# A change to a kernel

A Trainium2 kernel in Tile. Each change is traced through the code before it is run; then its result is given, and at the end why.

## The inputs

From the reference program:

~~~python
D_MODEL = 1024
BATCH = 1
SEQ = 1024
DEPTH = 1
PLE_DIM = 256
ATTN_HEADS = 8
ATTN_KV_HEADS = 2
ATTN_HEAD_DIM = 64
ATTN_GROUPS = ATTN_HEADS // ATTN_KV_HEADS
WINDOW = 128
ATTN_BLOCK = 128
ROPE_THETA = 10000.0
DN_HEADS = 4
DN_HEAD_DIM = 128
DN_CONV = 4
DN_CHUNK = 64
D_FF = 4 * D_MODEL
EPS = 1e-6
ATTN_Q = ATTN_HEADS * ATTN_HEAD_DIM
ATTN_KV = ATTN_KV_HEADS * ATTN_HEAD_DIM
DN_W = DN_HEADS * DN_HEAD_DIM
MIX_WIDTH = ATTN_Q + DN_W
SPLIT_SIZES = (ATTN_Q, ATTN_KV, ATTN_KV, DN_W, DN_W, DN_W, DN_W, DN_HEADS, DN_HEADS)
D_IN = sum(SPLIT_SIZES)
CONV_CH = 3 * DN_W
D_MIX = D_MODEL
POOL_WINDOWS = (2, 4, 8, 16)
POOL_GROUPS = len(POOL_WINDOWS)
POOL_CH = 64
POOL_WIDTH = POOL_GROUPS * POOL_CH
MAX_WIN = max(POOL_WINDOWS)
HGRN_WIDTH = D_MIX - POOL_WIDTH
HGRN_HEAD_DIM = 128
HGRN_HEADS = HGRN_WIDTH // HGRN_HEAD_DIM
CHUNK = 64
D_FF_2 = 4 * D_MODEL
RMS_EPS = 1e-5
IN_WIDTH = POOL_WIDTH + 4 * HGRN_WIDTH
_drawn_inputs = setup_inputs
def setup_inputs(seed=0):
    out = dict(first_inputs(seed))
    for name, value in second_inputs(seed + 1).items():
        if name != "x":
            out[name + "_2"] = value
    return out
def setup_inputs(seed=0):
    import zlib
    import numpy as np
    out = dict(_drawn_inputs(seed))
    spreads = {}
    factors = {'norm_mix': 3.431,
     'dn_norm': 5.731,
     'sinks': 64.0,
     'norm_mlp': 8.507,
     'norm_ple': 200.0,
     'p': 6.068,
     'w_ple_gate': 8.0,
     'w_ple_proj': 6.09}
    for name, (base, spread) in spreads.items():
        noise = np.random.default_rng([zlib.crc32(name.encode()), seed]).standard_normal(out[name].shape)
        drawn = base * np.exp(spread * noise) if base else spread * noise
        out[name] = __import__('jax').numpy.asarray(drawn.astype(out[name].dtype))
    for name, factor in factors.items():
        out[name] = (out[name] * factor).astype(out[name].dtype)
    return out
~~~

## The kernel

This version passes the check below. Parts that the changes do not touch are left out, as marked.

~~~python
import numpy as np
from contextlib import ExitStack
import concourse.bass as bass
import concourse.tile as tile
from concourse import mybir
from concourse._compat import with_exitstack
F32 = mybir.dt.float32
F32R = mybir.dt.float32r
I32 = mybir.dt.int32
ACTF = mybir.ActivationFunctionType
ALU = mybir.AluOpType
AX = mybir.AxisListType
S = 1024
D = 1024
KD = D // 128
H = 512
NC = S // 128
COLS = {}
_n = 0
for _name, _w in [
    ("norm_mix", 8), ("norm_mlp", 8), ("norm_ple", 8), ("norm_final", 8), ("norm_mix_2", 8),
    ("norm_mlp_2", 8), ("final_2", 8), ("conv", 48), ("dn_norm", 1), ("hgrn_g", 6), ("lb", 6),
    ("pool_scale", 2), ("a_log", 4), ("dt_bias", 4), ("sinks", 8), ("pool_inv", 2),
# ... lines 24 to 28 left out
_n = 0
for _name, _w in [
    ("ident", 128), ("ones", 128), ("triu", 128), ("slow", 128), ("perm", 128), ("masks", 7 * 128),
    ("amask", 256), ("sel", 8), ("pool_first", 32),
]:
    CC[_name] = (_n, _n + _w)
    _n += _w
NCONST = _n
TAPS = None
@with_exitstack
def block_kernel(ctx: ExitStack, tc: tile.TileContext, A):
    nc = tc.nc
    V, SC, G, PE = nc.vector, nc.scalar, nc.gpsimd, nc.tensor
    const = ctx.enter_context(tc.tile_pool(name="const", bufs=1))
# ... lines 43 to 50 stand in the diff
    def tl(pool, tag, bufs, w=H, dt=F32):
        return pool.tile([128, w], dt, tag=tag, name=tag, bufs=bufs)
    def tt(tag):
        return tl(pt, tag, TBUFS[tag])
    def tu():
        return pu.tile([128, H], F32R, tag="u", name="u")
    def mmps():
        return psm.tile([128, H], F32, tag="m", name="m")
    def axps():
        return psx.tile([128, H], F32, tag="x", name="x")
    def sm(w, tag):
        return tl(pt, tag, 3, w)
    def tap(name, t):
        if TAPS is not None and name in TAPS:
            nc.sync.dma_start(out=TAPS[name], in_=t)
    smalls = const.tile([128, NSMALL], F32, name="smalls")
    nc.scalar.dma_start(out=smalls, in_=A["smalls"])
    consts = const.tile([128, NCONST], F32, name="consts")
    nc.scalar.dma_start(out=consts, in_=A["consts"])
    def small(name, i=0, n=1):
        a = COLS[name][0] + i
        return smalls[:, a:a + n]
    def cst(name):
        a, b = CC[name]
        return consts[:, a:b]
    ident, ones, triu, slow = cst("ident"), cst("ones"), cst("triu"), cst("slow")
    def mask(l):
        return cst("masks")[:, l * 128:(l + 1) * 128]
    def b4(ap, n=4):
        return ap.unsqueeze(1).to_broadcast([128, n, 128])
    def g4(t, n=4):
        return t.rearrange("p (a b) -> p a b", a=n)
    def col4(ap3):
        return ap3.to_broadcast([128, ap3.shape[1], 128])
    def hs(h):
        return slice(h * H, (h + 1) * H)
    def cs(c):
        return slice(c * 128, (c + 1) * 128)
    def split(src, hi, lo):
        SC.copy(hi, src)
        V.tensor_tensor(lo, src, hi.bitcast(F32), ALU.subtract)
    def load_w(src):
        raw = tl(pw, "wr", 2, 1024)
        nc.sync.dma_start(out=raw, in_=src)
        hi, lo = tl(pw, "wh", 3, 1024, F32R), tl(pw, "wl", 3, 1024, F32R)
        split(raw, hi, lo)
        return hi, lo
    def acc(ps, w, off, x):
        whi, wlo = w
        for k, (xh, xl) in enumerate(x):
            s = slice(off + k * 128, off + (k + 1) * 128)
# ... lines 102 to 104 left out
    def rsqrt(v, r, a):
        V.tensor_scalar(r.bitcast(I32), v.bitcast(I32), 1, None, ALU.arith_shift_right)
        V.tensor_scalar(r.bitcast(I32), r.bitcast(I32), -1.0, float(0x5F3759DF), ALU.mult, ALU.add)
        for _ in range(3):
            V.tensor_tensor(a, r, r, ALU.mult)
            V.scalar_tensor_tensor(a, v, -0.5, a, ALU.mult, ALU.mult)
            V.scalar_tensor_tensor(r, a, 1.5, r, ALU.add, ALU.mult)
        return r
    def rms(x, eps):
        a = tt("ac")
        SC.activation(a, x[0], ACTF.Square)
        for k in range(1, KD):
            sq = tt("sq")
            SC.activation(sq, x[k], ACTF.Square)
            V.tensor_tensor(a, a, sq, ALU.add)
        ps = axps()
        for c in range(4):
            PE.matmul(ps[:, c:c + 1], a[:, cs(c)], ones[:, 0:1], start=True, stop=True)
# ... lines 123 to 129 stand in the diff
        return ps
    def normed(x, gname, eps):
        r = rms(x, eps)
        u = []
        for k in range(KD):
            f = tt("f")
            V.scalar_tensor_tensor(f, x[k], small(gname, k), r, ALU.mult, ALU.mult)
            hi, lo = tu(), tu()
# ... lines 138 to 144 stand in the diff
                for j, w in enumerate(ws):
# ... lines 146 to 151 stand in the diff
        if direct:
            hi, lo = tu(), tu()
            split(f, hi, lo)
            mix["u"][h, i] = (hi, lo)
        else:
            nc.scalar.dma_start(out=mix["d"][cs(i), hs(h)], in_=f)
    def mix_in(mix, h):
        x = []
        for i in range(KD):
            if (h, i) not in mix["u"]:
                f = tt("f")
                nc.scalar.dma_start(out=f, in_=mix["d"][cs(i), hs(h)])
                hi, lo = tu(), tu()
                split(f, hi, lo)
# ... lines 166 to 175 stand in the diff
            V.tensor_tensor(v, v, row, ALU.mult)
        V.tensor_scalar(v, v, 1.0 / 128, eps, ALU.mult, ALU.add)
        rsqrt(v, r, a)
# ... lines 179 to 188 stand in the diff
    u = []
    with scope("x0") as px:
        for h in range(2):
            x = []
            for k in range(KD):
                t = tl(px, "x", 16)
                nc.sync.dma_start(out=t, in_=A["xT"][cs(k), hs(h)])
                x.append(t)
            u.append(normed(x, "norm_mix", 1e-6))
    e1 = ctx.enter_context(ExitStack())
    p1 = e1.enter_context(scope("p1"))
    rawba = const.tile([128, 64], F32, name="rawba")
    nc.scalar.dma_start(out=rawba, in_=A["w_ba"])
    wba = tl(pw, "wh", 3, 1024, F32R)
    V.memset(wba.bitcast(F32), 0.0)
    w3 = wba.rearrange("p (k c) -> p k c", k=KD)
    r3 = rawba.rearrange("p (k c) -> p k c", k=KD)
    SC.copy(w3[:, :, 0:8], r3)
    V.tensor_tensor(w3[:, :, 8:16], r3, w3[:, :, 0:8].bitcast(F32), ALU.subtract)
    baF = tl(p1, "y", 9)
    baT = axps()
    for h in range(2):
        ps = mmps()
        for k in range(KD):
            PE.matmul(ps, wba[:, cs(k)], u[h][k][0], start=(k == 0), stop=False)
            PE.matmul(ps, wba[:, cs(k)], u[h][k][1], start=False, stop=(k == KD - 1))
        SC.copy(baF[0:16, :], ps[0:16, :])
        for c in range(4):
            o = (4 * h + c) * 8
            PE.matmul(baT[:, o:o + 8], baF[0:16, cs(c)], cst("sel")[0:16, :], start=True, stop=True)
    ba = const.tile([128, 64], F32, name="ba")
    V.tensor_copy(ba, baT[:, 0:64])
    ba3 = ba.rearrange("p (c x) -> p c x", c=NC)
    def c3(name, w=32):
        t = const.tile([128, w], F32, name=name)
        return t, t.rearrange("p (c x) -> p c x", x=4)
    beta, beta3 = c3("beta")
    tmp, tmp3 = c3("tmp")
    SC.activation(beta3, ba3[:, :, 0:4], ACTF.Sigmoid)
    xa, xa3 = c3("xa")
    V.tensor_tensor(xa3, ba3[:, :, 4:8], small("dt_bias", 0, 4).unsqueeze(1).to_broadcast([128, NC, 4]), ALU.add)
    ea = const.tile([128, 4], F32, name="ea")
    SC.activation(ea, small("a_log", 0, 4), ACTF.Exp)
    SC.activation(tmp, xa, ACTF.Abs)
    SC.activation(tmp, tmp, ACTF.Exp, scale=-1.0)
    zz, _ = c3("zz")
    V.tensor_scalar(zz, tmp, 2.0, None, ALU.add)
    V.reciprocal(zz, zz)
    V.tensor_tensor(zz, zz, tmp, ALU.mult)
    z2, _ = c3("z2")
    V.tensor_tensor(z2, zz, zz, ALU.mult)
    V.tensor_scalar(tmp, z2, 1.0 / 17, 1.0 / 15, ALU.mult, ALU.add)
    for i in (13, 11, 9, 7, 5, 3, 1):
        V.tensor_tensor(tmp, tmp, z2, ALU.mult)
        V.tensor_scalar(tmp, tmp, 1.0 / i, None, ALU.add)
    V.scalar_tensor_tensor(tmp, tmp, 2.0, zz, ALU.mult, ALU.mult)
    V.scalar_tensor_tensor(tmp, xa, 0.0, tmp, ALU.max, ALU.add)
    gg, gg3 = c3("gg")
    V.tensor_tensor(gg3, tmp3, ea.unsqueeze(1).to_broadcast([128, NC, 4]), ALU.mult)
    V.tensor_scalar(gg, gg, -1.0, None, ALU.mult)
    ps = axps()
    PE.matmul(ps[:, 0:32], triu, gg, start=True, stop=True)
    PE.matmul(ps[:, 32:64], slow, gg, start=True, stop=True)
    PE.matmul(ps[:, 64:96], ones, gg, start=True, stop=True)
    dec, dec3 = c3("dec", 96)
    SC.activation(dec, ps[:, 0:96], ACTF.Exp)
    eG3, ekd3, dl3 = dec3[:, 0:8], dec3[:, 8:16], dec3[:, 16:24]
    neg, neg3 = c3("neg")
    V.tensor_scalar(neg, dec[:, 0:32], -1.0, None, ALU.mult)
    tap("gg", gg)
    tap("beta", beta)
    def attn_in(pool):
        cosT, sinT = tl(pool, "cos", 1, S), tl(pool, "sin", 1, S)
        nc.scalar.dma_start(out=cosT, in_=A["cos"])
        nc.scalar.dma_start(out=sinT, in_=A["sin"])
# ... lines 264 to 329 stand in the diff
        y = []
        z = tl(p1, "z", 4)
        def ev(i, h, ps):
            if i == 3:
                SC.activation(z, ps, ACTF.Sigmoid)
                V.tensor_tensor(z, ps, z, ALU.mult)
                return
            x = tl(p1, "x", 4, H + 3)
            tail = tails[:, (j * 3 + i) * 3:(j * 3 + i) * 3 + 3]
            SC.copy(x[:, 3:], ps)
            G.tensor_copy(x[:, 0:3], tail)
            if h == 0:
                G.tensor_copy(tail, x[:, H:])
            cw = lambda tp: small("conv", (i * 4 + j) * 4 + tp)
            t = tl(p1, "y", 9)
            SC.activation(t, x[:, 3:], ACTF.Copy, scale=cw(3))
            for s in (1, 2, 3):
                V.scalar_tensor_tensor(t, x[:, 3 - s:3 - s + H], cw(3 - s), t, ALU.mult, ALU.add)
            r = tt("r")
# ... lines 349 to 356 stand in the diff
        c0 = h * 4
        sl = lambda t3: t3[:, c0:c0 + 4, j:j + 1]
        flat = lambda t3: t3[:, c0:c0 + 4, j]
        if j == 0 and h == 0:
            tap("qF", qF)
            tap("kF", kF)
# ... lines 363 to 369 stand in the diff
        n2, rn, w8 = sm(8, "n2"), sm(8, "rn"), sm(8, "w8")
        V.tensor_scalar(n2, ps[:, 0:8], 1e-6, None, ALU.add)
        rsqrt(n2, rn, w8)
        kn, bb, qs = sm(4, "kn"), sm(4, "bb"), sm(4, "qs")
        V.tensor_tensor(kn, n2[:, 4:8], rn[:, 4:8], ALU.mult)
# ... lines 375 to 399 stand in the diff
        L = tl(pool, "L", 2)
        SC.copy(L, ps)
# ... lines 402 to 407 stand in the diff
                PE.transpose(px[:, cs(c)], X[:, cs(c)], ident)
            py = axps()
            for c in range(4):
                PE.matmul(py[:, cs(c)], L[:, cs(c)], X[:, cs(c)], start=True, stop=True)
# ... lines 412 to 427 stand in the diff
        vr = tl(pool, "vr", 1)
        V.tensor_tensor(g4(vr), g4(ps), col4(kn.unsqueeze(2)), ALU.mult)
        ps = axps()
        for c in range(4):
# ... lines 432 to 501 stand in the diff
                if h == 0:
                    hid.append((tl(p2, "hid", 10, S, F32R), tl(p2, "hid", 10, S, F32R)))
                hi, lo = hid[i]
                r = tt("r")
# ... lines 506 to 512 stand in the diff
                for h in range(2):
                    for i in range(2):
                        for m2 in range(2):
                            m = (2 * p + i) * 2 + m2
# ... lines 517 to 527 stand in the diff
            for k in range(2):
                t = tt("f")
                nc.scalar.dma_start(out=t, in_=A["pT"][cs(k), hs(h)])
# ... lines 531 to 537 stand in the diff
            nc.sync.dma_start(out=raw, in_=A["w_proj"][i])
            hi, lo = tl(p2, "hid", 10, S, F32R), tl(p2, "hid", 10, S, F32R)
            split(raw, hi, lo)
            wp.append((hi, lo))
        def ple_ev(i, h, ps):
            r = tt("r")
            SC.activation(r, ps, ACTF.Sigmoid)
            p2_ = axps()
# ... lines 546 to 560 stand in the diff
    V.tensor_tensor(lbm, small("lb", 0, 6), small("lb", 0, 6), ALU.subtract)
    SC.activation(lbm, lbm, ACTF.Exp)
    V.reciprocal(lbs, lbm)
    V.tensor_tensor(lbm, lbm, lbs, ALU.mult)
    V.tensor_tensor(lbs, lbm, lbm, ALU.subtract)
    V.tensor_scalar(lbm, lbs, -1.0, 1.0, ALU.mult, ALU.add)
# ... lines 567 to 577 stand in the diff
            G.tensor_tensor(s[:, 1:], x[i][:, 1:], x[i][:, :S - 1], ALU.add)
            if i == 1:
                s2 = tb()
                G.tensor_copy(s2[:, 0:2], s[:, 0:2])
                G.tensor_tensor(s2[:, 2:], s[:, 2:], s[:, :S - 2], ALU.add)
                s = tb()
                G.tensor_copy(s[:, 0:4], s2[:, 0:4])
                G.tensor_tensor(s[:, 4:], s2[:, 4:], s2[:, :S - 4], ALU.add)
            w = 2 if i == 0 else 8
            s2 = tb()
            G.tensor_copy(s2[0:64, :], s[0:64, :])
            G.tensor_copy(s2[64:128, 0:w], s[64:128, 0:w])
            G.tensor_tensor(s2[64:128, w:], s[64:128, w:], s[64:128, :S - w], ALU.add)
            V.scalar_tensor_tensor(s[:, 16:], s2[:, 16:], small("pool_inv", i), x[i][:, 16:], ALU.mult, ALU.subtract)
# ... lines 592 to 625 stand in the diff
        def scores(mk):
            for h in range(2):
                ps = axps()
# ... lines 629 to 656 stand in the diff
            states = []
            for c in range(4):
                states.append(st)
                new = tl(p3, "S", 6, 128)
                if st is None:
                    V.tensor_copy(new, pk[:, cs(c)])
# ... lines 663 to 699 stand in the diff
    def put(name, v):
        c[: v.shape[0], CC[name][0]:CC[name][0] + v.shape[1]] = v
    put("ident", np.eye(128))
    put("ones", np.ones((128, 128)))
    put("triu", i[:, None] <= i[None, :])
    put("slow", i[:, None] > i[None, :])
    put("perm", (i[:, None] ^ 32) == i[None, :])
    ms = []
    for l in range(7):
        b = 1 << l
        same = (i[:, None] // (2 * b)) == (i[None, :] // (2 * b))
        ms.append(same & ((i[:, None] // b) % 2 == 0) & ((i[None, :] // b) % 2 == 1))
    put("masks", np.concatenate(ms, 1))
    prev = np.where(i[None, :] > i[:, None], 0.0, -1e30)
    cur = np.where(i[None, :] <= i[:, None], 0.0, -1e30)
    put("amask", np.concatenate([prev, cur], 1))
    put("sel", (np.arange(16)[:, None] % 8) == np.arange(8)[None, :])
    first = np.zeros((128, 32))
    for t in range(2):
        for half in range(2):
            win = (2, 4, 8, 16)[2 * t + half]
            first[half * 64:half * 64 + 64, t * 16:(t + 1) * 16] = 1.0 / np.minimum(np.arange(16) + 1, win)
    put("pool_first", first)
    return c
def _rope():
    inv = (1.0 / (np.float32(10000.0) ** (np.arange(32, dtype=np.float32) * np.float32(2.0 / 64)))).astype(np.float32)
    ang = (np.arange(S, dtype=np.float32)[:, None] * inv[None, :]).astype(np.float32).astype(np.float64)
# ... lines 727 to 735 left out
def _arrays(x, p, norm_mix, w_in, conv_w, a_log, dt_bias, dn_norm, sinks, w_o, norm_mlp, w_up, w_down,
            norm_ple, w_ple_gate, w_ple_proj, norm_final, norm_mix_g_2, w_in_2, pool_w_2, pool_scale_2,
            hgrn_lb_logits_2, hgrn_norm_g_2, w_out_2, norm_mlp_g_2, w_up_2, w_down_2, final_norm_g_2):
    a = {}
    a["xT"] = x[0].T
    a["pT"] = p[0, 0].T
# ... lines 742 to 796 left out
~~~

## The check

Each version is built for the chip and then run in the instruction-level simulator with its race detector on. The run must end, and the outputs must be finite and agree with the reference within bounds. A version can fail by a data race, a semaphore race, a deadlock, NaN or inf, wrong values, a read of memory that it has not written, or a refusal by the build. The simulator fills memory that was never written with NaN and refuses most reads of bytes that still belong to an earlier tile. Tile gives a tile its slot at its first write; tiles of one tag take their slots in the order in which the code first writes them, while other ready work may be reordered; a deadlock over slots is found when the kernel is built. The race detector takes semaphore waits and drains, with what follows from them, as order. Queue order serves between TensorE's matmuls and transposes, except in the row-tile case below; on another engine it does not order a compute instruction's write after an earlier compute instruction's read, whatever the distance. It also counts as data races, when nothing orders them, two engines on one PSUM bank and 32-partition quadrant, reads included; two matmuls from different row tiles of one tiling mode into one bank and quadrant; and two Pool instructions in which different Q7 cores both read or both write the same 16 partitions, the cores being counted from each operand's start partition. A wait on an engine's compute instruction covers its earlier compute instructions. Most reads of SBUF or PSUM bytes last written under another tensor's name are refused, padding included.

## Change 1, to the kernel above

~~~diff
--- before.py
+++ after.py
@@ -43,8 +43,8 @@
     pt = ctx.enter_context(tc.tile_pool(name="pt", bufs=2))
     pw = ctx.enter_context(tc.tile_pool(name="pw", bufs=3))
     pu = ctx.enter_context(tc.tile_pool(name="pu", bufs=32))
-    psm = ctx.enter_context(tc.tile_pool(name="psm", bufs=3, space=bass.MemoryType.PSUM))
-    psx = ctx.enter_context(tc.tile_pool(name="psx", bufs=5, space=bass.MemoryType.PSUM))
+    psm = ctx.enter_context(tc.tile_pool(name="psm", bufs=2, space=bass.MemoryType.PSUM))
+    psx = ctx.enter_context(tc.tile_pool(name="psx", bufs=6, space=bass.MemoryType.PSUM))
     dram = ctx.enter_context(tc.tile_pool(name="dram", bufs=1, space=bass.MemoryType.DRAM))
     def scope(name):
         return tc.tile_pool(name=name, bufs=1, reuse_waits="tile")
@@ -123,7 +123,7 @@
         v, r, w = sm(4, "v4"), sm(4, "r4"), sm(4, "a4")
         V.tensor_scalar(v, ps[:, 0:4], 1.0 / D, eps, ALU.mult, ALU.add)
         rsqrt(v, r, w)
-        d = tt("sq")
+        d = tt("ac")
         V.tensor_tensor(g4(d), b4(ident), col4(r.unsqueeze(2)), ALU.mult)
         ps = axps()
         PE.matmul(ps, ones, d, start=True, stop=True)
@@ -138,7 +138,7 @@
             split(f, hi, lo)
             u.append((hi, lo))
         return u
-    def proj(u, srcs, evac, halves=(0, 1)):
+    def proj(u, srcs, evac, halves=(0, 1), between=None):
         for i in range(0, len(srcs), 2):
             ws = [load_w(s) for s in srcs[i:i + 2]]
             for h in halves:
@@ -146,6 +146,30 @@
                     ps = mmps()
                     acc(ps, w, 0, u[h])
                     evac(i + j, h, ps)
+                    yield
+                if between is not None and h == 0 and i + 2 >= len(srcs):
+                    between()
+    def run(*tasks):
+        for t in tasks:
+            for _ in t:
+                pass
+    def weave(tasks, width, fill=None, rate=1.0):
+        tasks, live, due = list(tasks), [], 0.0
+        while tasks or live:
+            while tasks and len(live) < width:
+                live.append(tasks.pop(0))
+                if len(live) > 1:
+                    break
+            for t in list(live):
+                if next(t, "end") == "end":
+                    live.remove(t)
+            due += rate
+            while due >= 1:
+                due -= 1
+                if fill is not None:
+                    next(fill, None)
+        if fill is not None:
+            run(fill)
     def mix_new(name):
         return {"d": dram.tile([D, S], F32, name=name), "u": {}}
     def mix_out(mix, i, h, f, direct):
@@ -166,10 +190,10 @@
                 mix["u"][h, i] = (hi, lo)
             x.append(mix["u"][h, i])
         return x
-    def head_out(o, eps, gcol, gate, mix, i, h, direct, row=None):
-        sq = tt("sq")
+    def head_out(pool, o, eps, gcol, gate, mix, i, h, direct, row=None):
+        sq = tl(pool, "tmp", NTMP)
         SC.activation(sq, o, ACTF.Square)
-        v, r, a = sm(4, "v4"), sm(4, "r4"), sm(4, "a4")
+        v, r, a = sm(4, "hv"), sm(4, "hr"), sm(4, "ha")
         V.tensor_reduce(v, g4(sq), AX.X, ALU.add)
         if row is not None:
             V.tensor_tensor(v, v, row, ALU.mult)
@@ -179,10 +203,11 @@
         if row is not None:
             V.tensor_tensor(r, r, row, ALU.mult)
         G.tensor_tensor(g4(o), g4(o), col4(r.unsqueeze(2)), ALU.mult)
+        yield
         ps = axps()
         for c in range(4):
             PE.transpose(ps[:, cs(c)], o[:, cs(c)], ident)
-        f = tt("f")
+        f = tl(pool, "tmp", NTMP)
         V.scalar_tensor_tensor(f, ps, gcol, gate, ALU.mult, ALU.mult)
         mix_out(mix, i, h, f, direct)
     mix = mix_new("mix1")
@@ -264,66 +289,67 @@
         dst = [tl(pool, f"qk{i}", 1, S) for i in range(5)]
         vT = tl(pool, "vT", 1, S)
         def ev(i, h, ps):
-            x = tt("e")
-            SC.copy(x, ps)
+            x = tl(pool, "e", 1)
+            SC.activation(x, ps, ACTF.Copy, scale=0.125 if i < 4 else 1.0)
+            pp = axps()
             if i < 5:
-                pp = axps()
                 PE.matmul(pp, cst("perm"), x, start=True, stop=True)
                 t = tt("r")
                 V.tensor_tensor(t, pp, sinT[:, hs(h)], ALU.mult)
                 G.tensor_tensor(x, x, cosT[:, hs(h)], ALU.mult)
                 G.tensor_tensor(dst[i][:, hs(h)], x, t, ALU.add)
             else:
-                pp = axps()
                 for c in range(4):
                     PE.transpose(pp[:, cs(c)], x[:, cs(c)], ident)
                 SC.copy(vT[:, hs(h)], pp)
-        proj(u, [A["w_in"][16 + i] for i in range(6)], ev)
-        return dst[:4], dst[4], vT
-    def attn(pool, qr, kr, vT):
-        for n in range(NC):
-            first = n == 0
-            w = 128 if first else 256
-            k0 = n * 128 if first else (n - 1) * 128
-            po = axps()
-            for kv in range(2):
-                r = slice(kv * 64, kv * 64 + 64)
-                e = tl(pool, "prob", 2, 1024)
-                e3 = e[:, :4 * w].rearrange("p (j k) -> p j k", j=4)
-                am = cst("amask")[:, 256 - w:256]
-                for jj in range(2):
-                    ps = axps()
-                    p3 = ps[:, :2 * w].rearrange("p (j k) -> p j k", j=2)
-                    for i in range(2):
-                        PE.matmul(p3[:, i], qr[2 * jj + i][r, cs(n)], kr[r, k0:k0 + w], start=True, stop=True)
-                    V.scalar_tensor_tensor(e3[:, 2 * jj:2 * jj + 2], p3, 0.125,
-                                           am.unsqueeze(1).to_broadcast([128, 2, w]), ALU.mult, ALU.add)
-                m = sm(4, "am")
-                V.tensor_reduce(m, e3, AX.X, ALU.max)
-                sk = small("sinks", kv * 4, 4)
-                V.tensor_tensor(m, m, sk, ALU.max)
-                den = sm(4, "ad")
-                V.tensor_tensor(den, sk, m, ALU.subtract)
-                SC.activation(den, den, ACTF.Exp)
-                V.tensor_scalar(m, m, -1.0, None, ALU.mult)
-                for i in range(4):
-                    SC.activation(e3[:, i], e3[:, i], ACTF.Exp, bias=m[:, i:i + 1])
-                s4 = sm(4, "as")
-                V.tensor_reduce(s4, e3, AX.X, ALU.add)
-                V.tensor_tensor(den, den, s4, ALU.add)
-                V.reciprocal(den, den)
-                G.tensor_tensor(e3, e3, den.unsqueeze(2).to_broadcast([128, 4, w]), ALU.mult)
-                for q in range(w // 128):
-                    pp = axps()
-                    for i in range(4):
-                        PE.transpose(pp[:, cs(i)], e3[:, i, cs(q)], ident)
-                    pT = tt("r")
-                    SC.copy(pT, pp)
-                    b = (k0 // 128 + q) * 128 + kv * 64
-                    PE.matmul(po[r, :], vT[:, b:b + 64], pT, start=(q == 0), stop=(q == w // 128 - 1))
-            f = tt("f")
-            SC.copy(f, po)
-            nc.scalar.dma_start(out=mix["d"][0:512, cs(n)].rearrange("(i p) t -> p i t", p=128), in_=g4(f))
+        return (dst[:4], dst[4], vT), proj(u, [A["w_in"][16 + i] for i in range(6)], ev)
+    def attn(pool, qr, kr, vT, n, kv):
+        w = 128 if n == 0 else 256
+        k0 = n * 128 + 128 - w
+        nb = w // 128
+        r = slice(kv * 64, kv * 64 + 64)
+        am = cst("amask")[:, 256 - w:256].unsqueeze(1).to_broadcast([128, 2, w])
+        po = axps()
+        for jj in range(2):
+            ps = axps()
+            p3 = ps[:, :2 * w].rearrange("p (j k) -> p j k", j=2)
+            for i in range(2):
+                PE.matmul(p3[:, i], qr[2 * jj + i][r, cs(n)], kr[r, k0:k0 + w], start=True, stop=True)
+            e = tl(pool, "prob", 4)
+            e3 = e[:, :2 * w].rearrange("p (j k) -> p j k", j=2)
+            V.tensor_tensor(e3, p3, am, ALU.add)
+            yield
+            m, nm, den, s2 = sm(2, "am"), sm(2, "an"), sm(2, "ad"), sm(2, "as")
+            sk = small("sinks", kv * 4 + 2 * jj, 2)
+            V.tensor_reduce(m, e3, AX.X, ALU.max)
+            V.tensor_tensor(m, m, sk, ALU.max)
+            V.tensor_scalar(nm, m, -1.0, None, ALU.mult)
+            for i in range(2):
+                SC.activation(e3[:, i], e3[:, i], ACTF.Exp, bias=nm[:, i:i + 1], accum_out=s2[:, i:i + 1])
+            V.tensor_tensor(den, sk, m, ALU.subtract)
+            SC.activation(den, den, ACTF.Exp)
+            V.tensor_tensor(den, den, s2, ALU.add)
+            V.reciprocal(den, den)
+            for i in range(2):
+                V.tensor_scalar(e3[:, i], e3[:, i], den[:, i:i + 1], None, ALU.mult)
+            yield
+            pp = axps()
+            for q in range(nb):
+                for i in range(2):
+                    PE.transpose(pp[:, cs(2 * q + i)], e3[:, i, cs(q)], ident)
+            pT = tl(pool, "pT", 2)
+            SC.copy(pT[:, :2 * w], pp[:, :2 * w])
+            yield
+            for q in range(nb):
+                b = k0 + q * 128
+                PE.matmul(po[r, jj * 256:jj * 256 + 256], vT[:, b + kv * 64:b + kv * 64 + 64],
+                          pT[:, q * 256:q * 256 + 256], start=(q == 0), stop=(q == nb - 1))
+        f = tl(pool, "f", 1)
+        SC.copy(f[r, :], po[r, :])
+        nc.scalar.dma_start(
+            out=mix["d"][0:512, cs(n)].rearrange("(i q) t -> q i t", q=128)[r],
+            in_=f[r, :].rearrange("p (i t) -> p i t", i=4),
+        )
     tails = const.tile([128, 36], F32, name="tails")
     V.memset(tails, 0.0)
     def delta_in(j, h):
@@ -349,8 +375,7 @@
             SC.activation(r, t, ACTF.Sigmoid)
             G.tensor_tensor(t, t, r, ALU.mult)
             y.append(t)
-        proj(u, [A["w_in"][4 * j + i] for i in range(4)], ev, (h,))
-        return y, z
+        return (y, z), proj(u, [A["w_in"][4 * j + i] for i in range(4)], ev, (h,))
     states = {}
     def delta(pool, j, h, y, z):
         qF, kF, vF = y
@@ -363,7 +388,7 @@
             tap("vF", vF)
         ps = axps()
         for i in range(2):
-            sq = tt("sq")
+            sq = tl(pool, "tmp", NTMP)
             SC.activation(sq, y[i], ACTF.Square)
             for c in range(4):
                 PE.matmul(ps[:, 4 * i + c:4 * i + c + 1], sq[:, cs(c)], ones[:, 0:1], start=True, stop=True)
@@ -375,25 +400,27 @@
         V.tensor_tensor(bb, rn[:, 4:8], rn[:, 4:8], ALU.mult)
         V.tensor_tensor(bb, bb, flat(beta3), ALU.mult)
         V.tensor_scalar(qs, rn[:, 0:4], 128.0 ** -0.5, None, ALU.mult)
-        gt = tt("e")
+        gt = tl(pool, "tmp", NTMP)
         G.tensor_tensor(g4(gt), b4(triu), col4(sl(gg3)), ALU.mult)
         ps = axps()
         PE.matmul(ps, slow, gt, start=True, stop=True)
         dT = tl(pool, "dT", 1)
         SC.activation(dT, ps, ACTF.Exp)
         G.tensor_tensor(g4(dT), g4(dT), b4(triu), ALU.mult)
-        dB = tl(pool, "dB", 1)
-        G.tensor_tensor(g4(dB), g4(dT), col4(bb.unsqueeze(2)), ALU.mult)
+        yield
         ps = axps()
         for c in range(4):
             PE.matmul(ps[:, cs(c)], kF[:, cs(c)], kF[:, cs(c)], start=True, stop=True)
         U = tl(pool, "U", 1)
-        V.tensor_tensor(U, ps, dB, ALU.mult)
+        for c in range(4):
+            V.scalar_tensor_tensor(U[:, cs(c)], ps[:, cs(c)], bb[:, c:c + 1], dT[:, cs(c)], ALU.mult, ALU.mult)
+        yield
         ps = axps()
         for c in range(4):
             PE.matmul(ps[:, cs(c)], kF[:, cs(c)], qF[:, cs(c)], start=True, stop=True)
         aT = tl(pool, "aT", 2)
         V.tensor_tensor(aT, ps, dT, ALU.mult)
+        yield
         ps = axps()
         for c in range(4):
             PE.transpose(ps[:, cs(c)], U[:, cs(c)], ident)
@@ -402,6 +429,7 @@
         X = tl(pool, "X", 2)
         V.tensor_tensor(g4(X), g4(U), b4(mask(0)), ALU.mult)
         V.tensor_tensor(g4(X), b4(ident), g4(X), ALU.subtract)
+        yield
         for l in range(1, 7):
             px = axps()
             for c in range(4):
@@ -412,16 +440,19 @@
             Y, T = tl(pool, "Y", 2), tl(pool, "T", 2)
             SC.copy(T, px)
             V.tensor_tensor(g4(Y), g4(py), b4(mask(l)), ALU.mult)
+            yield
             pz = axps()
             for c in range(4):
                 PE.matmul(pz[:, cs(c)], T[:, cs(c)], Y[:, cs(c)], start=True, stop=True)
             V.tensor_tensor(X, X, pz, ALU.subtract)
+            yield
         ps = axps()
         for c in range(4):
             PE.transpose(ps[:, cs(c)], kF[:, cs(c)], ident)
         nkg, kd = tl(pool, "nkg", 1), tl(pool, "kd", 2)
         V.tensor_tensor(g4(nkg), g4(ps), col4(sl(neg3)), ALU.mult)
         V.tensor_tensor(g4(kd), g4(ps), col4(sl(ekd3)), ALU.mult)
+        yield
         ps = axps()
         for c in range(4):
             PE.transpose(ps[:, cs(c)], vF[:, cs(c)], ident)
@@ -432,70 +463,74 @@
             PE.matmul(ps[:, cs(c)], nkg[:, cs(c)], X[:, cs(c)], start=True, stop=True)
         wT = tl(pool, "wT", 2)
         SC.copy(wT, ps)
+        yield
         ps = axps()
         for c in range(4):
             PE.matmul(ps[:, cs(c)], X[:, cs(c)], vr[:, cs(c)], start=True, stop=True)
         un = tl(pool, "un", 2)
         V.tensor_tensor(g4(un), g4(ps), col4(bb.unsqueeze(2)), ALU.mult)
         st = states.get(j)
-        before = []
-        for c in range(4):
-            before.append(st)
+        c1 = 1 if st is None else 0
+        pq = axps()
+        for c in range(4):
+            yield
             if st is not None:
+                PE.matmul(pq[:, cs(c)], qF[:, cs(c)], st, start=True, stop=True)
                 pv = axps()
                 PE.matmul(pv[:, 0:128], wT[:, cs(c)], st, start=True, stop=True)
                 V.scalar_tensor_tensor(un[:, cs(c)], pv[:, 0:128], bb[:, c:c + 1], un[:, cs(c)], ALU.mult, ALU.add)
             pk = axps()
             PE.matmul(pk[:, 0:128], kd[:, cs(c)], un[:, cs(c)], start=True, stop=True)
-            new = tl(pool, "S", 11, 128)
+            new = tl(pool, "S", 6, 128)
             if st is None:
                 SC.copy(new, pk[:, 0:128])
             else:
                 V.scalar_tensor_tensor(new, st, dl3[:, c0 + c, j:j + 1], pk[:, 0:128], ALU.mult, ALU.add)
             st = new
         states[j] = st
+        yield
         po = axps()
         for c in range(4):
             PE.matmul(po[:, cs(c)], aT[:, cs(c)], un[:, cs(c)], start=True, stop=True)
-        c1 = 1 if before[0] is None else 0
-        pq = axps()
-        for c in range(c1, 4):
-            PE.matmul(pq[:, cs(c)], qF[:, cs(c)], before[c], start=True, stop=True)
-        o = tt("f")
+        o = tl(pool, "tmp", NTMP)
         if c1:
             SC.copy(o[:, 0:128], po[:, 0:128])
         r = slice(c1 * 128, H)
         V.tensor_tensor(g4(o[:, r], 4 - c1), g4(pq[:, r], 4 - c1), col4(eG3[:, c0 + c1:c0 + 4, j:j + 1]), ALU.mult)
         V.tensor_tensor(o[:, r], o[:, r], po[:, r], ALU.add)
-        head_out(o, 1e-6, small("dn_norm"), z, mix, 4 + j, h, h == 1 or j >= 2, qs)
+        yield from head_out(pool, o, 1e-6, small("dn_norm"), z, mix, 4 + j, h, h == 1 or j >= 2, qs)
     i_ = {}
+    def delta_ins(*jh):
+        for j, h in jh:
+            x, t = delta_in(j, h)
+            yield from t
+            i_[j, h] = x
+    def after(fill, key, make):
+        while key not in i_:
+            next(fill, None)
+        yield from make(*i_.pop(key))
     with scope("attn") as pool:
-        qkv = attn_in(pool)
-        i_[0, 0] = delta_in(0, 0)
-        i_[1, 0] = delta_in(1, 0)
-        attn(pool, *qkv)
+        qkv, t = attn_in(pool)
+        run(t, delta_ins((0, 0)))
+        weave([attn(pool, *qkv, n, kv) for n in range(NC) for kv in range(2)], 3,
+              delta_ins((1, 0), (2, 0)), 0.1)
     with scope("delta") as pool:
         order = [(j, h) for h in range(2) for j in range(4)]
-        for n, (j, h) in enumerate(order):
-            delta(pool, j, h, *i_.pop((j, h)))
-            if n + 2 < len(order):
-                i_[order[n + 2]] = delta_in(*order[n + 2])
+        fill = delta_ins(*order[3:])
+        weave([after(fill, jh, lambda *x, jh=jh: delta(pool, *jh, *x)) for jh in order], 2, fill, 0.2)
     e1.close()
-    def add_out(mix, W, src):
-        hh = [[None] * KD, [None] * KD]
+    def add_out(mix, W, src, between):
         def ev(i, h, ps):
             x = tl(p2, "h", 16)
             nc.scalar.dma_start(out=x, in_=src[cs(i), hs(h)])
             V.tensor_tensor(x, ps, x, ALU.add)
             hh[h][i] = x
-        proj([mix_in(mix, h) for h in range(2)], [W[i] for i in range(KD)], ev)
-        return hh
+        run(proj([mix_in(mix, h) for h in range(2)], [W[i] for i in range(KD)], ev, between=between))
     def taph(name):
         for h in range(2):
             for k in range(KD):
                 tap(f"{name}{h}{k}", hh[h][k])
-    def mlp(up, dn, gname, eps):
-        u = [normed(hh[h], gname, eps) for h in range(2)]
+    def mlp(u, up, dn, between):
         for g in range(8):
             hid = []
             def ev(i, h, ps):
@@ -506,7 +541,7 @@
                 SC.activation(r, ps, ACTF.Relu)
                 V.tensor_tensor(r, r, r, ALU.mult)
                 split(r, hi[:, hs(h)], lo[:, hs(h)])
-            proj(u, [up[4 * g + i] for i in range(4)], ev)
+            run(proj(u, [up[4 * g + i] for i in range(4)], ev))
             x = [[(a[:, hs(h)], b[:, hs(h)]) for a, b in hid] for h in range(2)]
             for p in range(2):
                 ws = [load_w(dn[4 * g + 2 * p + i]) for i in range(2)]
@@ -517,11 +552,23 @@
                             ps = mmps()
                             acc(ps, ws[i], m2 * 512, x[h])
                             V.tensor_tensor(hh[h][m], hh[h][m], ps, ALU.add)
+                    if h == 0 and g == 7 and p == 1:
+                        between()
+    class Normed(list):
+        def __init__(self, gname, eps):
+            self.f = lambda h: normed(hh[h], gname, eps)
+        def __call__(self):
+            self.append(self.f(len(self)))
     xs = dram.tile([D, S], F32, name="xs")
+    hh = [[None] * KD, [None] * KD]
     with scope("p2") as p2:
-        hh = add_out(mix, A["w_o"], A["xT"])
+        un = Normed("norm_mlp", 1e-6)
+        add_out(mix, A["w_o"], A["xT"], un)
+        un()
         taph("h1_")
-        mlp(A["w_up"], A["w_down"], "norm_mlp", 1e-6)
+        ug = Normed("norm_ple", 1e-6)
+        mlp(un, A["w_up"], A["w_down"], ug)
+        ug()
         taph("h2_")
         pp_ = [[], []]
         for h in range(2):
@@ -531,7 +578,6 @@
                 hl = tl(p2, "hid", 10, S, F32R)
                 split(t, hl[:, 0:H], hl[:, H:])
                 pp_[h].append((hl[:, 0:H], hl[:, H:]))
-        u = [normed(hh[h], "norm_ple", 1e-6) for h in range(2)]
         wp = []
         for i in range(2):
             raw = tl(pw, "wr", 2, 1024)
@@ -546,15 +592,50 @@
             acc(p2_, wp[i // 4], (i % 4) * 256, pp_[h])
             V.tensor_tensor(r, r, p2_, ALU.mult)
             G.tensor_tensor(hh[h][i], hh[h][i], r, ALU.add)
-        proj(u, [A["w_gate"][i] for i in range(KD)], ple_ev)
-        taph("h3_")
         u = []
-        for h in range(2):
-            r = rms(hh[h], 1e-6)
+        def norms():
+            h = len(u)
+            sums = [tt("ac"), tt("ac")]
             for k in range(KD):
-                V.scalar_tensor_tensor(hh[h][k], hh[h][k], small("norm_final", k), r, ALU.mult, ALU.mult)
+                for i, a in enumerate(sums):
+                    sq = a if k == 0 else tt("sq")
+                    SC.activation(sq, hh[h][k], ACTF.Square, scale=small("norm_final", k) if i else 1.0)
+                    if k:
+                        (V if i else G).tensor_tensor(a, a, sq, ALU.add)
+            ps = axps()
+            for i, a in enumerate(sums):
+                for c in range(4):
+                    PE.matmul(ps[:, 4 * i + c:4 * i + c + 1], a[:, cs(c)], ones[:, 0:1], start=True, stop=True)
+            v, r, w = [sm(4, f"v4{i}") for i in range(2)], [sm(4, f"r4{i}") for i in range(2)], sm(4, "a4")
+            V.tensor_scalar(v[0], ps[:, 0:4], 1.0 / D, 1e-6, ALU.mult, ALU.add)
+            rsqrt(v[0], r[0], w)
+            V.tensor_tensor(v[1], r[0], r[0], ALU.mult)
+            V.scalar_tensor_tensor(v[1], v[1], 1.0 / D, ps[:, 4:8], ALU.mult, ALU.mult)
+            V.tensor_scalar(v[1], v[1], 1e-5, None, ALU.add)
+            rsqrt(v[1], r[1], w)
+            V.tensor_tensor(r[1], r[1], r[0], ALU.mult)
+            R = []
+            for i in range(2):
+                d = tt("ac")
+                V.tensor_tensor(g4(d), b4(ident), col4(r[1 - i].unsqueeze(2)), ALU.mult)
+                p = axps()
+                PE.matmul(p, ones, d, start=True, stop=True)
+                R.append(p)
+            uu = []
+            for k in range(KD):
+                f = tt("f")
+                V.scalar_tensor_tensor(f, hh[h][k], gfm[:, k:k + 1], R[0], ALU.mult, ALU.mult)
+                hi, lo = tu(), tu()
+                split(f, hi, lo)
+                uu.append((hi, lo))
+            u.append(uu)
+            for k in range(KD):
+                V.scalar_tensor_tensor(hh[h][k], hh[h][k], small("norm_final", k), R[1], ALU.mult, ALU.mult)
                 nc.scalar.dma_start(out=xs[cs(k), hs(h)], in_=hh[h][k])
-            u.append(normed(hh[h], "norm_mix_2", 1e-5))
+        gfm = const.tile([128, KD], F32, name="gfm")
+        V.tensor_tensor(gfm, small("norm_final", 0, KD), small("norm_mix_2", 0, KD), ALU.mult)
+        run(proj(ug, [A["w_gate"][i] for i in range(KD)], ple_ev, between=norms))
+        norms()
         taph("x2_")
     lbs = const.tile([128, 6], F32, name="lbs")
     lbm = const.tile([128, 6], F32, name="lbm")
@@ -567,11 +648,12 @@
     mix = mix_new("mix2")
     wbd = const.tile([128, 256], F32, name="wbd")
     nc.scalar.dma_start(out=wbd, in_=A["pool_w"])
-    def pool_mix(u):
+    def pool_in():
         x = [tb(), tb()]
         def ev(i, h, ps):
             SC.copy(x[i][:, hs(h)], ps)
-        proj(u, [A["w_in_2"][i] for i in range(2)], ev)
+        return x, proj(u, [A["w_in_2"][i] for i in range(2)], ev)
+    def pool_mix(x):
         for i in range(2):
             s = tb()
             G.tensor_copy(s[:, 0:1], x[i][:, 0:1])
@@ -592,34 +674,34 @@
             V.tensor_tensor(s[:, 0:16], s2[:, 0:16], cst("pool_first")[:, i * 16:(i + 1) * 16], ALU.mult)
             V.tensor_tensor(s[:, 0:16], s[:, 0:16], x[i][:, 0:16], ALU.subtract)
             for h in range(2):
+                yield
                 ps = axps()
                 PE.matmul(ps, wbd[:, cs(i)], s[:, hs(h)], start=True, stop=True)
-                f = tt("f")
+                f = tl(p3, "tmp", NTMP)
                 SC.activation(f, ps, ACTF.Copy, scale=small("pool_scale", i))
                 mix_out(mix, i, h, f, False)
     def hgrn_in(j):
         q, f, k, vT = tb(), tb(), tb(), tb()
         gs = [tl(p3, "g", 4), tl(p3, "g", 4)]
         def ev(i, h, ps):
-            e = tt("e")
+            if i == 1:
+                kh, fh = k[:, hs(h)], f[:, hs(h)]
+                SC.activation(kh, ps, ACTF.Sigmoid, scale=-1.0)
+                SC.activation(fh, ps, ACTF.Sigmoid)
+                G.tensor_scalar(kh, kh, lbm[:, j:j + 1], None, ALU.mult)
+                G.tensor_scalar(fh, fh, lbm[:, j:j + 1], lbs[:, j:j + 1], ALU.mult, ALU.add)
+                return
+            e = tl(p3, "e", 2)
             if i == 2:
                 SC.copy(e, ps)
                 pp = axps()
                 for c in range(4):
                     PE.transpose(pp[:, cs(c)], e[:, cs(c)], ident)
                 SC.copy(vT[:, hs(h)], pp)
-                return
-            if i == 1:
-                kh, fh = k[:, hs(h)], f[:, hs(h)]
-                SC.activation(kh, ps, ACTF.Sigmoid, scale=-1.0)
-                SC.activation(fh, ps, ACTF.Sigmoid)
-                G.tensor_scalar(kh, kh, lbm[:, j:j + 1], None, ALU.mult)
-                G.tensor_scalar(fh, fh, lbm[:, j:j + 1], lbs[:, j:j + 1], ALU.mult, ALU.add)
             else:
                 SC.activation(e, ps, ACTF.Sigmoid)
                 V.tensor_tensor(q[:, hs(h)] if i == 0 else gs[h], ps, e, ALU.mult)
-        proj(u, [A["w_in_2"][2 + 4 * j + i] for i in range(4)], ev)
-        return q, f, k, vT, gs
+        return (q, f, k, vT, gs), proj(u, [A["w_in_2"][2 + 4 * j + i] for i in range(4)], ev)
     def hgrn(j, q, f, k, vT, gs):
         sc = tb()
         G.memset(sc, 0.0)
@@ -629,28 +711,30 @@
                 for c in range(4):
                     PE.matmul(ps[:, cs(c)], k[:, cs(4 * h + c)], q[:, cs(4 * h + c)], start=True, stop=True)
                 V.copy_predicated(g4(sc[:, hs(h)]), b4(mk.bitcast(I32)), g4(ps))
-        scores(ident)
+                yield
+        yield from scores(ident)
         V.tensor_tensor(q, q, f, ALU.mult)
         tot = f
         for l in range(7):
             b = 1 << l
-            scores(mask(l))
+            yield from scores(mask(l))
             nb = S // (2 * b)
             t4 = tot[:, :2 * nb].rearrange("p (n x) -> p n x", x=2)
             q4 = q.rearrange("p (n x b) -> p n x b", x=2, b=b)
             k4 = k.rearrange("p (n x b) -> p n x b", x=2, b=b)
             V.tensor_tensor(q4[:, :, 1], q4[:, :, 1], t4[:, :, 0:1].to_broadcast([128, nb, b]), ALU.mult)
             G.tensor_tensor(k4[:, :, 0], k4[:, :, 0], t4[:, :, 1:2].to_broadcast([128, nb, b]), ALU.mult)
-            new = tl(p3, "tot", 2)
-            G.tensor_tensor(new[:, :nb], t4[:, :, 0], t4[:, :, 1], ALU.mult)
+            new = tl(p3, f"tot{l}", 1, nb)
+            G.tensor_tensor(new, t4[:, :, 0], t4[:, :, 1], ALU.mult)
             tot = new
         st = None
         for h in range(2):
             ps = axps()
             for c in range(4):
                 PE.transpose(ps[:, cs(c)], k[:, cs(4 * h + c)], ident)
-            kT = tt("r")
+            kT = tl(p3, "kT", 1)
             SC.copy(kT, ps)
+            yield
             pk = axps()
             for c in range(4):
                 PE.matmul(pk[:, cs(c)], kT[:, cs(c)], vT[:, cs(4 * h + c)], start=True, stop=True)
@@ -663,37 +747,49 @@
                 else:
                     V.scalar_tensor_tensor(new, st, tot[:, 4 * h + c:4 * h + c + 1], pk[:, cs(c)], ALU.mult, ALU.add)
                 st = new
+            yield
             po = axps()
             for c in range(4):
                 n = 4 * h + c
                 PE.matmul(po[:, cs(c)], sc[:, cs(n)], vT[:, cs(n)], start=True, stop=states[c] is None)
                 if states[c] is not None:
                     PE.matmul(po[:, cs(c)], q[:, cs(n)], states[c], start=False, stop=True)
-            o = tt("f")
+            o = tl(p3, "tmp", NTMP)
             SC.copy(o, po)
-            head_out(o, 1e-5, small("hgrn_g", j), gs[h], mix, 2 + j, h, j >= 4)
+            yield from head_out(p3, o, 1e-5, small("hgrn_g", j), gs[h], mix, 2 + j, h, j >= 4)
+    i_ = {}
+    def hgrn_ins(*js):
+        for j in js:
+            x, t = hgrn_in(j)
+            yield from t
+            i_[j] = x
     with scope("p3") as p3:
         def tb():
-            return tl(p3, "b", 15, S)
-        prev = hgrn_in(0)
-        for j in range(1, 6):
-            nxt = hgrn_in(j)
-            hgrn(j - 1, *prev)
-            prev = nxt
-        hgrn(5, *prev)
-        pool_mix(u)
+            return tl(p3, "b", 14, S)
+        run(hgrn_ins(0, 1))
+        fill = hgrn_ins(2, 3, 4, 5)
+        weave([after(fill, j, lambda *x, j=j: hgrn(j, *x)) for j in range(4)], 1, fill, 0.35)
+        x, t = pool_in()
+        weave([pool_mix(x), hgrn(4, *i_.pop(4)), hgrn(5, *i_.pop(5))], 3, t, 1.0)
     with scope("p4") as p2:
-        hh = add_out(mix, A["w_out_2"], xs)
+        un = Normed("norm_mlp_2", 1e-5)
+        add_out(mix, A["w_out_2"], xs, un)
+        un()
         taph("h5_")
-        mlp(A["w_up_2"], A["w_down_2"], "norm_mlp_2", 1e-5)
-        taph("h6_")
-        for h in range(2):
+        def final():
+            h = final.h
+            final.h += 1
             r = rms(hh[h], 1e-5)
             for k in range(KD):
                 t = tt("f")
                 V.scalar_tensor_tensor(t, hh[h][k], small("final_2", k), r, ALU.mult, ALU.mult)
                 nc.sync.dma_start(out=A["out"][cs(k), hs(h)], in_=t)
-TBUFS = {"sq": 2, "ac": 1, "e": 2, "r": 2, "f": 2}
+        final.h = 0
+        mlp(un, A["w_up_2"], A["w_down_2"], final)
+        final()
+        taph("h6_")
+NTMP = 3
+TBUFS = {"sq": 2, "ac": 2, "r": 2, "f": 2}
 def _consts():
     c = np.zeros((128, NCONST), np.float32)
     i = np.arange(128)
~~~

### Trace

1. The diff, in order.
- psm goes 3 to 2 banks, psx 5 to 6, total 8.
- `rms`: `d` moves from tag `sq` to `ac` (now 2 slots).
- `proj` becomes a generator with `between`; `run` and `weave` are new.
- `head_out`: pool tags `tmp`, small tags `hv/hr/ha`, one yield.
- `attn`: one task per (n, kv), tags `prob` 4, `pT` 2, `f` 1; q scaled by 0.125 at evacuation.
- `delta`: yields, `dB` gone, `pq` filled inside the c loop, `S` 11 to 6.
- p2: `Normed`, `between`, fused `norms`, `gfm`.
- p3: `pool_in`/`pool_mix` split, `hgrn` a generator, tag `b` 15 to 14, `tot{l}`, `kT`, `e`.
- p4: `final` as `between`. TBUFS loses `e`; NTMP = 3.

2. Is the attention algebra kept? 0.125 on i < 4 passes through the linear rope, so `V.tensor_tensor(e3, p3, am, ALU.add)` equals the old scaled sum. Transposes land at `cs(2 * q + i)`, and `po[r, jj*256:...]` reads `pT[:, q*256:...]`, giving column head 2jj+i. The sinks slice `kv * 4 + 2 * jj` matches. The jj=1 start clears bits, not the finished jj=0 data, so nothing is lost.

3. Slots in the attn weave. Round 1 starts t0 and t1 (the break comes only at two live), round 2 adds t2. Rounds: t0 A, B, C, D+A. `pT` is written in C and read in D. Round 3: t0 and t1 hold two; round 4: both run D before t2's C. Later tasks start at least one round apart. `prob` holds at most 3 of 4. PSUM: three `po` plus a transient is 4 of 6. Closed.

4. Delta weave, width 2, t0 and t1 in step. `dT` has one slot: t1's write waits for t0's `aT`. Held meanwhile are t1's decay bank and its two kF products, leaving room for t0's bank. `U`, `nkg`, `vr` behave alike: t1's `vr` waits for t0's `un` matmul, whose bank comes after t1's `wT` bank, and that needs only `nkg`, freed by t0's `wT` matmul. No cycle. `S`: st is last read in the segment that writes `new`, so four states plus one is 5 of 6. `tmp`: two `o` plus one `sq` is 3.

5. Can the fill block delta? y has 9 slots, held by (0,0), (1,0), (2,0). Round 5 asks for a tenth, freed only by delta (0,0) later. The fill's tags (`m`, `wr/wh/wl`, `x`, `y`, `z`, `r`) are not among delta's, so delta proceeds and frees it. Direct outputs need 12 `u` slots, and u[0] gives 16 once (3,0) is projected. No cycle follows.

6. Space in the delta scope, bytes per partition. const: 7328 + about 576 + 3104 = 11008. pt: 16384 + 20 small tags × 96 = 18304. pw 32768, pu 65536. p1: 18432 + 8320 + 8192 = 34944. delta: 23 × 2048 + 3072 = 50176. The total is 212736. The Trainium skill's SBUF page puts usable space at about 208 KiB, so it fits by about 100 bytes. p3: 57344 + 8192 + 6144 + 4096 + 2048 + 3072 + 4064 = 84960, with 127616 below it: 212576, which also fits. Part of the column list is left out, so a small doubt stays.

7. `between` in `add_out`: it fires after h = 0 of the last pair, when hh[0][0..7] are set. mix u[0]'s 16 slots have had their last read. In `mlp`, g = 7, p = 1, h = 0 completes all eight m of hh[0]. Both orders hold.

8. `norms`: v1 = r0²·Σ(x·g)²/D + 1e-5, then r1·r0; R[0] comes from r[1] and goes with `gfm`, R[1] from r[0] with norm_final. This is the old composition. `G` adds touch SBUF only; the two `ac` sums are free before `d`. Correct.

9. First p3 weave: `run(hgrn_ins(0, 1))` fills j = 0, 1, and `after` pulls the fill until `i_` has the key, so each hgrn task starts on completed inputs. Afterwards `run(fill)` finishes 4 and 5, so `i_.pop(4)` and `i_.pop(5)` exist.

10. Second p3 weave: `x, t = pool_in()` and `weave([pool_mix(x), hgrn(4, ...), hgrn(5, ...)], 3, t, 1.0)`. Who writes x before pool_mix reads it? `pool_in` only does `x = [tb(), tb()]` and returns `proj(...)`. As `proj` now holds a `yield`, that call runs none of its body; the only writes, `SC.copy(x[i][:, hs(h)], ps)`, occur when `t` is advanced. Round 1: live = [pool_mix, hgrn(4)]. `next(pool_mix)` runs s = tb(), `G.tensor_copy(s[:, 0:1], x[i][:, 0:1])` with i = 0, then `G.tensor_tensor(s[:, 1:], x[i][:, 1:], x[i][:, :S - 1], ALU.add)` over all 1024 columns, and on to the first `yield` inside `for h`. Only then does `due += rate` reach 1 and `next(fill, None)` issue item (i=0, h=0).

11. Could something else supply the data? `pool_mix` is not wrapped in `after`, its first yield stands below these reads, and no other line writes x. The half h=1 of x[0] arrives in round 2. Dependencies follow traced order, so the later SC.copy can only be ordered after the read, never before it. The tile even lacks a slot when read, since a slot comes with the first write. This is certain on every schedule. x[1] would be read in round 3, around its own writes, also too early for its second half.

12. p4: `final` mirrors the old tail per half, with h counted by `final.h`. No fault there.

13. Weighing: steps 10 and 11 give a certain read of an unwritten tile, independent of timing. Slot cycles and the tight space sums closed. The forecast is a read of never-written memory, reported either while the kernel is traced and built or at the Pool copy; a refusal in another form is the lesser alternative.

Verdict before the run: it reads memory that it has not written, or goes out of bounds (chance of passing: 4 in 100).

### Result

The version deadlocked.

~~~text
DeadlockException: Deadlock detected!
Tile f_14788 (needed by I-14789, InstDMACopy from kernel.py::187) is waiting for a slot of tag 'f' (without tag= or offset=, a tile's tag is its name) of pool 'pt' (bufs=2); all of that tag's slots are held by f_14776, f_14782.
Tile wh_14980 (needed by I-14982, InstTensorCopy from kernel.py::90) is waiting for a slot of tag 'wh' (without tag= or offset=, a tile's tag is its name) of pool 'pw' (bufs=3); all of that tag's slots are held by wh_14850, wh_14856, wh_14974.
Tile wr_15102 (needed by I-15103, InstDMACopy from kernel.py::94) is waiting for a slot of tag 'wr' (without tag= or offset=, a tile's tag is its name) of pool 'pw' (bufs=2); all of that tag's slots are held by wr_14978, wr_15096.
Tile tot6_14548 (needed by I-14549, InstTensorTensor from kernel.py::728) is waiting for a slot of tag 'tot6' (without tag= or offset=, a tile's tag is its name) of pool 'p3' (bufs=1); all of that tag's slots are held by tot6_14518.
If the tiles on a line above must be live at the same time, raise bufs= for their tag or give some of them another tag.
  line 889, in kernel: with tile.TileContext(nc) as tc:
~~~

## Trying a fix

The message's root is `tot6`: `tot6_14548` waits for the single slot held by `tot6_14518`. In the last weave `hgrn(5)` trails `hgrn(4)` by one round. Task 5 writes `tot6`, then its first-half `S` tiles, whose updates read it. All these `S` tiles precede task 4's second-half `S` tiles, and only the updates writing those give task 4's `tot6` its last reads. `S` keeps that order, so the ring closes. The `f`, `wh` and `wr` waits likely queue behind it. `new = tl(p3, f"tot{l}", 1, nb)` set it off. Tags `tot0` to `tot5` die one level later, before such a ring; `tot6` alone needs two slots. Steps 10 and 11 also hold: `pool_mix` must be traced after `x` is written, so its task should first exhaust `t`.

~~~diff
--- before.py
+++ after.py
@@ -725,5 +725,5 @@
             V.tensor_tensor(q4[:, :, 1], q4[:, :, 1], t4[:, :, 0:1].to_broadcast([128, nb, b]), ALU.mult)
             G.tensor_tensor(k4[:, :, 0], k4[:, :, 0], t4[:, :, 1:2].to_broadcast([128, nb, b]), ALU.mult)
-            new = tl(p3, f"tot{l}", 1, nb)
+            new = tl(p3, f"tot{l}", 2 if l == 6 else 1, nb)
             G.tensor_tensor(new, t4[:, :, 0], t4[:, :, 1], ALU.mult)
             tot = new
@@ -771,5 +771,8 @@
         weave([after(fill, j, lambda *x, j=j: hgrn(j, *x)) for j in range(4)], 1, fill, 0.35)
         x, t = pool_in()
-        weave([pool_mix(x), hgrn(4, *i_.pop(4)), hgrn(5, *i_.pop(5))], 3, t, 1.0)
+        def pool_task():
+            yield from t
+            yield from pool_mix(x)
+        weave([pool_task(), hgrn(4, *i_.pop(4)), hgrn(5, *i_.pop(5))], 3)
     with scope("p4") as p2:
         un = Normed("norm_mlp_2", 1e-5)
~~~

Two `tot6` slots let task 5 write without task 4's last read. The cost is 32 bytes per partition against the roughly 250 that step 6 leaves. `pool_task` still projects one item per round and mixes from round 5, with both halves written. Tag `b` then peaks at 8 + 2 + 2 + 2 = 14 of 14. `S` reaches 6 of 6. The risk is a fault past the old deadlock, such as a Pool core race between half-partition and full operations. Chance of passing: 66 in 100.

The patched version passed the check.

The pass shows that the two hunks together end the deadlock; neither was run alone. The second leaves the rounds of `hgrn(4)` and `hgrn(5)` as they were, so by the code it is the second `tot6` slot that opens the ring. The patched version was not run on a chip. The patch cures both faults and keeps the weave; `pool_mix` merely starts four rounds later. Of the updates, "which read it" fails for c = 0, a plain `V.tensor_copy`. Starting `hgrn(5)` only after `hgrn(4)` would also break the ring, at the cost of their overlap.

## Why change 1 failed

A slot frees after its tile's last use, and tiles of one tag are first written in code order. Where two tasks interleave, one tag's slot and another tag's order can therefore wait on each other. Before the change each `hgrn` call was traced to its end before the next began, so all its uses of `tot` and `S` stood before the next call's first writes to them.

The second fault has its own rule: dependencies follow traced order, so a generator's writes exist only once it is advanced. The old `proj` ran at once.

On a chip. The build stops while the instructions are being ordered, so no program exists and nothing reaches a chip.

The trace in hindsight. No step walked `tot{l}` and `S` through the last weave. Step 6 counted `tot{l}` only as bytes, step 10 followed only x, and step 13 said "Slot cycles and the tight space sums closed". A round count from `scores(mask(6))` to the h=1 states would have shown one slot for two overlapping tasks, and task 5's first-half `S` tiles standing before task 4's second-half ones.

Steps 10 and 11 found a second fault that the printed code supports, but the build stopped first, so no run shows it. It likely did not cause this stop, since `hgrn(4)`'s `sc` follows `pool_mix`'s first `s` in tag `b`, yet work reached `tot6`. The patched version lacks it, through `yield from t` in `pool_task`.

Step 11 also misplaced the second half of x[0]: `proj` loops h outside j, so it arrives in round 3, not in round 2. The forecast in step 13 left out that a slot deadlock is found while the kernel is built, before any read runs.

To carry over. When tasks that ran in sequence are interleaved, take each shared tag with too few slots for the tiles that the tasks hold together, find the round of the last use that frees a slot, and check whether the other task's write falls before it while the order of another shared tag, or a chain of such waits, makes that last use wait behind the other task.
